# A change to a kernel

A Trainium2 kernel in Tile. Each change is traced through the code before it is run; then its result is given, and at the end why.

## The inputs

From the reference program:

~~~python
D_MODEL = 1024
BATCH = 1
SEQ = 512
DEPTH = 2
HEAD_DIM = 64
SWA_Q_HEADS = 8
SWA_KV_HEADS = 2
SWA_G = SWA_Q_HEADS // SWA_KV_HEADS
DSA_Q_HEADS = 8
DSA_KV_HEADS = 1
DSA_G = DSA_Q_HEADS // DSA_KV_HEADS
IDX_HEADS = 8
IDX_DIM = 32
TOPK_MAX = 256
WINDOW = 128
BLOCK = 128
ROPE_THETA = 10000.0
PLE_DIM = 256
MIX_WIDTH = (SWA_Q_HEADS + DSA_Q_HEADS) * HEAD_DIM
D_FF = -(-(8 * D_MODEL) // (3 * 256)) * 256
DN_ALPHA = (2 * DEPTH) ** 0.25
DN_BETA = (8 * DEPTH) ** -0.25
LN_EPS = 1e-5
NEG = -1e30
IN_SIZES = (SWA_Q_HEADS * HEAD_DIM, SWA_KV_HEADS * HEAD_DIM, SWA_KV_HEADS * HEAD_DIM,
            DSA_Q_HEADS * HEAD_DIM, DSA_KV_HEADS * HEAD_DIM, DSA_KV_HEADS * HEAD_DIM,
            IDX_HEADS * IDX_DIM, IDX_DIM, IDX_HEADS)
IN_COLS = sum(IN_SIZES)
kernel_name = "hymba_swa_sink_dsa_deepnorm_ple"
_drawn_inputs = setup_inputs
def setup_inputs(seed: int = 0) -> dict:
    key = jax.random.key(seed)
    ks = jax.random.split(key, 20)
    nrm = lambda k, shape, scale: jax.random.normal(k, shape, jnp.float32) * scale
    L = DEPTH
    offs = jax.random.randint(ks[2], (BATCH, 1), 0, 1024)
    positions = (offs + jnp.arange(SEQ)[None, :]).astype(jnp.int32)
    return {
        "x": nrm(ks[0], (BATCH, SEQ, D_MODEL), 1.0),
        "p": nrm(ks[1], (DEPTH, BATCH, SEQ, PLE_DIM), 1.0),
        "positions": positions,
        "ln_in_g": 1.0 + nrm(ks[3], (D_MODEL,), 0.02),
        "ln_in_b": nrm(ks[4], (D_MODEL,), 0.02),
        "w_in": nrm(ks[5], (L, D_MODEL, IN_COLS), D_MODEL ** -0.5),
        "attn_sinks": nrm(ks[6], (L, SWA_Q_HEADS), 0.5),
        "idx_k_g": 1.0 + nrm(ks[7], (L, IDX_DIM), 0.02),
        "idx_k_b": nrm(ks[8], (L, IDX_DIM), 0.02),
        "w_o": nrm(ks[9], (L, MIX_WIDTH, D_MODEL), DN_BETA * MIX_WIDTH ** -0.5),
        "ln1_g": 1.0 + nrm(ks[10], (L, D_MODEL), 0.02),
        "ln1_b": nrm(ks[11], (L, D_MODEL), 0.02),
        "w_gu": nrm(ks[12], (L, D_MODEL, 2 * D_FF), D_MODEL ** -0.5),
        "w_down": nrm(ks[13], (L, D_FF, D_MODEL), DN_BETA * D_FF ** -0.5),
        "w_pg": nrm(ks[14], (L, D_MODEL, D_MODEL), D_MODEL ** -0.5),
        "w_pp": nrm(ks[15], (L, PLE_DIM, D_MODEL), DN_BETA * PLE_DIM ** -0.5),
        "ln2_g": 1.0 + nrm(ks[16], (L, D_MODEL), 0.02),
        "ln2_b": nrm(ks[17], (L, D_MODEL), 0.02),
    }
def setup_inputs(seed=0):
    import zlib
    import numpy as np
    out = dict(_drawn_inputs(seed))
    spreads = {}
    factors = {'ln_in_g': 2.79, 'attn_sinks': 22.689, 'idx_k_g': 8.0, 'idx_k_b': 8.0, 'ln_in_b': 2.898}
    for name, (base, spread) in spreads.items():
        noise = np.random.default_rng([zlib.crc32(name.encode()), seed]).standard_normal(out[name].shape)
        drawn = base * np.exp(spread * noise) if base else spread * noise
        out[name] = __import__('jax').numpy.asarray(drawn.astype(out[name].dtype))
    for name, factor in factors.items():
        out[name] = (out[name] * factor).astype(out[name].dtype)
    return out
~~~

## The kernel

This version passes the check below. Parts that the changes do not touch are left out, as marked.

~~~python
import math
from contextlib import ExitStack
import numpy as np
import concourse.bass as bass
import concourse.tile as tile
from concourse import mybir
from concourse._compat import with_exitstack
F32 = mybir.dt.float32
F32R = mybir.dt.float32r
I32 = mybir.dt.int32
AF = mybir.ActivationFunctionType
OP = mybir.AluOpType
L = 2
S = 512
D = 1024
NT = S // 128
KT = D // 128
HD = 64
NH = 8
IH = 8
ID = 32
TOPK = 128
FF = 2816
PD = 256
EPS = 1e-5
ALPHA = (2 * L) ** 0.25
NEG = -1e30
TAKEN = -3e38
THETA = 10000.0
QA, KA, QB, KB, QI, NIN = 0, 512, 768, 1280, 1408, 1704
NSLOT, NTMP = 28, 12
D_GI, D_K, D_Q, AHEAD = 8.0, 7.0, 7.0, 2
IDX_PACE, NSTART, R_MAIN, R_TOP = 1.2, 2, 0.6, 1e-3
QS = [("a", 0), ("a", 1), ("b", 0), ("b", 1)]
class Order:
    def __init__(self):
        self.now = 0.0
        self.held = []
    def later(self, delay, fn):
        self.held.append((self.now + delay, fn))
    def tick(self, cost):
        self.now += cost
        while self.held and self.held[0][0] <= self.now:
            self.held.pop(0)[1]()
    def flush(self):
        while self.held:
            self.held.pop(0)[1]()
    def run(self, *streams):
        live = [[0.0, n, g, r] for n, (g, r) in enumerate(streams)]
        while live:
            live.sort(key=lambda e: e[:2])
# ... lines 52 to 66 left out
def hybrid_kernel(ctx: ExitStack, tc: tile.TileContext, x, p, positions, ln_in_g, ln_in_b, w_in,
# ... lines 68 to 70 left out
    PE, V, A, G, SP = nc.tensor, nc.vector, nc.scalar, nc.gpsimd, nc.sync
    const = ctx.enter_context(tc.tile_pool(name="const", bufs=1))
    wst = ctx.enter_context(tc.tile_pool(name="wst", bufs=3))
    wsp = ctx.enter_context(tc.tile_pool(name="wsp", bufs=5))
    slots = ctx.enter_context(tc.tile_pool(name="slots", bufs=NSLOT))
    tmp = ctx.enter_context(tc.tile_pool(name="tmp", bufs=NTMP))
    small = ctx.enter_context(tc.tile_pool(name="small", bufs=4))
    psum = ctx.enter_context(tc.tile_pool(name="psum", bufs=1, space=bass.MemoryType.PSUM))
    order = Order()
    def bank(tag, bufs, dt=F32):
        return psum.tile([128, 512], dt, name="bank", tag="bank", bufs=8)
    def acc():
        return bank("acc", 4)
    def slot(dt=F32R):
        return slots.tile([128, 512], dt, name="slot", tag="slot")
    def t2k(dt=F32):
        return tmp.tile([128, 512], dt, name="t2k", tag="t2k")
    def sm(n, name):
        return small.tile([128, n], F32, name=name, tag=name)
    def bcast_row(dst, src_ap, off, n):
        SP.dma_start(dst, bass.AP(tensor=src_ap.tensor, offset=src_ap.offset + off, ap=[[0, 128], [1, n]]))
    xt = []
    for t in range(NT):
        xt.append(const.tile([128, D], F32, name=f"x{t}"))
    def load_x(t):
        SP.dma_start(xt[t], x[0, t * 128:(t + 1) * 128, :])
    load_x(0)
    posi = const.tile([128, NT], I32, name="posi")
    SP.dma_start(posi, bass.AP(tensor=positions.tensor, offset=positions.offset, ap=[[1, 128], [128, NT]]))
    invf = const.tile([128, 48], F32, name="invf")
    bcast_row(invf, inv_freq, 0, 48)
    gb = {}
    def load_gb(key, g_ap, b_ap, off):
        g_t = const.tile([128, D], F32, name="lng", tag="lng")
        b_t = const.tile([128, D], F32, name="lnb", tag="lnb")
        bcast_row(g_t, g_ap, off, D)
        bcast_row(b_t, b_ap, off, D)
        gb[key] = (g_t, b_t)
    load_gb("in", ln_in_g, ln_in_b, 0)
    load_x(1)
    wq = []
    def plan(a, *cols, extra=False):
        wq.append((a, cols, extra))
    def rows(w, k, a, c0, c1):
        return w[k * 128:(k + a) * 128, c0:c1]
    GROUPS = ((0, 6), (6, FF // 256))
    for l in range(L):
        for k in range(0, KT, 2):
            plan(2, rows(w_in[l], k, 2, QI, NIN))
        for k in range(0, KT, 2):
            plan(2, rows(w_in[l], k, 2, KA, KA + 256), rows(w_in[l], k, 2, KB, KB + 128))
        for c in (QA, QA + 256, QB, QB + 256):
            for k in range(0, KT, 4):
                plan(4, rows(w_in[l], k, 4, c, c + 256))
        for k0 in (0, 4):
            for h in range(2):
                for k in range(k0, k0 + 4, 2):
                    plan(2, rows(w_o[l], k, 2, h * 512, (h + 1) * 512))
        for lo, hi in GROUPS:
            for f in range(lo, hi):
                for c in (f * 256, FF + f * 256):
                    for k in range(0, KT, 4):
                        plan(4, rows(w_gu[l], k, 4, c, c + 256))
            for h in range(2):
                for f in range(lo, hi):
                    plan(2, rows(w_down[l], 2 * f, 2, h * 512, (h + 1) * 512))
        for h in range(2):
            for k in range(0, KT, 2):
                plan(2, rows(w_pg[l], k, 2, h * 512, (h + 1) * 512), extra=h == 1)
            plan(2, rows(w_pp[l], 0, 2, h * 512, (h + 1) * 512), extra=h == 1)
    wst_live, w_live = {}, {}
    W_AHEAD, ST_AHEAD = 5, 3
    wpos = dict(dma=0, split=0, use=0, room=W_AHEAD)
    def w_pump():
        while True:
            go = False
            if wpos["dma"] < len(wq) and wpos["dma"] < wpos["split"] + ST_AHEAD:
                a, cols, _ = wq[wpos["dma"]]
                n = sum(ap.shape[1] for ap in cols)
                st = wst.tile([128, 1024], F32, name="wst", tag="wst")
                sv = st[:, :a * n].rearrange("p (a n) -> p a n", a=a)
                o = 0
                for ap in cols:
                    SP.dma_start(sv[:, :, o:o + ap.shape[1]], ap.rearrange("(a p) n -> p a n", p=128))
                    o += ap.shape[1]
                wst_live[wpos["dma"]] = st
                wpos["dma"] += 1
                go = True
            if wpos["split"] < wpos["dma"] and (wpos["room"] or wq[wpos["split"]][2]):
                i = wpos["split"]
                a, cols, extra = wq[i]
                n = sum(ap.shape[1] for ap in cols)
                st = wst_live.pop(i)
                if extra:
                    w = [[slot() for _ in range(a)] for _ in range(2)]
                    for k in range(a):
                        A.copy(w[0][k], st[:, k * n:(k + 1) * n])
                        V.tensor_tensor(w[1][k], st[:, k * n:(k + 1) * n], w[0][k], OP.subtract)
                    w_live[i] = w
                else:
                    wpos["room"] -= 1
                    w = wsp.tile([128, 2, 1024], F32R, name="wsp", tag="wsp")
                    A.copy(w[:, 0, :a * n], st[:, :a * n])
                    G.tensor_tensor(w[:, 1, :a * n], st[:, :a * n], w[:, 0, :a * n], OP.subtract)
                    w = w[:, :, :a * n].rearrange("p s (a n) -> p s a n", a=a)
                    w_live[i] = [[w[:, r, k] for k in range(a)] for r in range(2)]
                wpos["split"] += 1
                go = True
            if not go:
                return
    def w_take():
        i = wpos["use"]
        wpos["use"] += 1
        assert i in w_live, (i, wpos)
        return w_live.pop(i)
    def w_rel():
        wpos["room"] += 1
        w_pump()
    w_pump()
    load_x(2)
    load_x(3)
    def mm3(o, sh, sl, mh, ml, start, stop):
        PE.matmul(o, sh, mh, start=start, stop=False)
        PE.matmul(o, sh, ml, start=False, stop=False)
        PE.matmul(o, sl, mh, start=False, stop=stop)
    jp = const.tile([128, 128], I32, name="jp")
    G.iota(jp, pattern=[[1, 128]], base=0, channel_multiplier=-1)
    idf = const.tile([128, 128], F32, name="idf")
    V.tensor_scalar(idf, jp, 0.0, None, op0=OP.is_equal)
    idr = const.tile([128, 128], F32R, name="idr")
    V.tensor_copy(idr, idf)
    causal = const.tile([128, S], F32, name="causal")
    G.memset(causal[:, :S - 128], 0.0)
    V.tensor_scalar(causal[:, S - 128:], jp, 0.0, NEG, op0=OP.is_gt, op1=OP.mult)
    win = const.tile([128, 256], F32, name="win")
    V.tensor_scalar(win[:, :128], jp, 0.0, NEG, op0=OP.is_le, op1=OP.mult)
    V.tensor_copy(win[:, 128:], causal[:, S - 128:])
    sink = const.tile([128, L, NH], F32, name="sink")
    bcast_row(sink.rearrange("p a b -> p (a b)"), attn_sinks, 0, L * NH)
    ikg = const.tile([128, L, ID], F32, name="ikg")
    ikb = const.tile([128, L, ID], F32, name="ikb")
    bcast_row(ikg.rearrange("p a b -> p (a b)"), idx_k_g, 0, L * ID)
    bcast_row(ikb.rearrange("p a b -> p (a b)"), idx_k_b, 0, L * ID)
    def rstd_of(var, n=1):
        v = sm(n, f"lnv{n}")
        s = sm(n, f"lns{n}")
        t = sm(n, f"lnt{n}")
        V.tensor_scalar(v, var, EPS, None, op0=OP.add)
        V.tensor_scalar(t.bitcast(I32), v.bitcast(I32), 1, None, op0=OP.logical_shift_right)
        V.tensor_scalar(s.bitcast(I32), t.bitcast(I32), -1.0, float(0x5F3759DF), op0=OP.mult, op1=OP.add)
        for _ in range(3):
            if n == 1:
                V.scalar_tensor_tensor(t, s, s, v, op0=OP.mult, op1=OP.mult)
            else:
                V.tensor_tensor(t, s, s, OP.mult)
                V.tensor_tensor(t, t, v, OP.mult)
            V.tensor_scalar(t, t, -0.5, 1.5, op0=OP.mult, op1=OP.add)
            V.tensor_tensor(s, s, t, OP.mult)
        return s
    stats = {}
    def ln_stats(t, h):
        if h == 0:
            stats[t] = small.tile([128, 2, 6], F32, name="bst", tag="bst")
        V.bn_stats(stats[t][:, h, :], xt[t][:, h * 512:(h + 1) * 512])
    def ln_apply(t, key, last=False):
        g_t, b_t = gb[key]
        mv = sm(2, "bmv")
        V.bn_aggr(mv, stats.pop(t))
        rs = rstd_of(mv[:, 1:2])
        nm = sm(1, "lnm")
        V.scalar_tensor_tensor(nm, mv[:, 0:1], -1.0, rs, op0=OP.mult, op1=OP.mult)
        c = slice(512, D)
        A.activation(xt[t][:, c], xt[t][:, c], AF.Identity, bias=nm, scale=rs)
        c = slice(0, 512)
        V.scalar_tensor_tensor(xt[t][:, c], xt[t][:, c], mv[:, 0:1], g_t[:, c], op0=OP.subtract, op1=OP.mult)
        V.scalar_tensor_tensor(xt[t][:, c], xt[t][:, c], rs, b_t[:, c], op0=OP.mult, op1=OP.add)
        if last:
            SP.dma_start(out[0, t * 128:(t + 1) * 128, c], xt[t][:, c])
        c = slice(512, D)
        V.tensor_tensor(xt[t][:, c], xt[t][:, c], g_t[:, c], OP.mult)
        (V if last else G).tensor_tensor(xt[t][:, c], xt[t][:, c], b_t[:, c], OP.add)
        if last:
            SP.dma_start(out[0, t * 128:(t + 1) * 128, c], xt[t][:, c])
    fh = const.tile([128, KT, S], F32R, name="fh")
    fl = const.tile([128, KT, S], F32R, name="fl")
    def to_features(t):
        ts = slice(t * 128, (t + 1) * 128)
        for j in range(KT // 4):
            ps = bank("tp", 2)
            for i in range(4):
                k = 4 * j + i
                PE.transpose(ps[:, i * 128:(i + 1) * 128], xt[t][:, k * 128:(k + 1) * 128], idf)
            pv = ps.rearrange("p (a n) -> p a n", a=4)
            A.copy(fh[:, 4 * j:4 * j + 4, ts], pv)
            V.tensor_tensor(fl[:, 4 * j:4 * j + 4, ts], pv, fh[:, 4 * j:4 * j + 4, ts], OP.subtract)
    def ln_in(t):
        for h in range(2):
            ln_stats(t, h)
        ln_apply(t, "in")
    ln_in(0)
    ln_in(1)
    posf = const.tile([128, NT], F32, name="posf")
    V.tensor_copy(posf, posi)
    cos64 = const.tile([128, NT, 64], F32, name="cos64")
    sin64 = const.tile([128, NT, 64], F32, name="sin64")
    cos32 = const.tile([128, NT, 32], F32, name="cos32")
    sin32 = const.tile([128, NT, 32], F32, name="sin32")
    def split_bits(v, bits):
        e = math.floor(math.log2(abs(v)))
        q = 2.0 ** (e - bits + 1)
        return math.floor(v / q) * q
    def rotary():
        n = NT * 48
        ang, kk, aa = t2k(), t2k(), t2k()
        a3 = ang[:, :n].rearrange("p (t f) -> p t f", t=NT)
        V.tensor_tensor(a3, posf[:, :, None].to_broadcast([128, NT, 48]),
                        invf[:, None, :].to_broadcast([128, NT, 48]), OP.mult)
        magic = 1.5 * 2.0 ** 23
        for period, bits, terms in ((2 * math.pi * 4096, 7, 6), (2 * math.pi, 11, 4)):
            V.tensor_scalar(kk[:, :n], ang[:, :n], 1.0 / period, magic, op0=OP.mult, op1=OP.add)
            V.tensor_scalar(kk[:, :n], kk[:, :n], magic, None, op0=OP.subtract)
            rest = period
            for i in range(terms):
                c = split_bits(rest, bits) if i < terms - 1 else float(np.float32(rest))
                rest -= c
                V.scalar_tensor_tensor(ang[:, :n], kk[:, :n], -c, ang[:, :n], op0=OP.mult, op1=OP.add)
        lim = 3.1415925
        V.tensor_scalar(ang[:, :n], ang[:, :n], lim, -lim, op0=OP.min, op1=OP.max)
        V.tensor_scalar(kk[:, :n], ang[:, :n], -1.0, None, op0=OP.mult)
        V.tensor_tensor(kk[:, :n], kk[:, :n], ang[:, :n], OP.max)
        V.tensor_scalar(kk[:, :n], kk[:, :n], -1.0, math.pi / 2, op0=OP.mult, op1=OP.add)
        A.activation(aa[:, :n], ang[:, :n], AF.Sin)
        A.activation(kk[:, :n], kk[:, :n], AF.Sin)
        s3 = aa[:, :n].rearrange("p (t f) -> p t f", t=NT)
        c3 = kk[:, :n].rearrange("p (t f) -> p t f", t=NT)
        for c_t, s_t, f0, h in ((cos64, sin64, 0, 32), (cos32, sin32, 32, 16)):
            V.tensor_copy(c_t[:, :, :h], c3[:, :, f0:f0 + h])
            V.tensor_copy(c_t[:, :, h:], c3[:, :, f0:f0 + h])
            V.tensor_copy(s_t[:, :, h:], s3[:, :, f0:f0 + h])
            V.tensor_scalar(s_t[:, :, :h], s3[:, :, f0:f0 + h], -1.0, None, op0=OP.mult)
    rotary()
    ln_in(2)
    ln_in(3)
    def rope(src, t, n, d, hi, lo, dup, each=False):
        h = d // 2
        c_t, s_t = (cos64, sin64) if d == 64 else (cos32, sin32)
        if each:
            c_t, s_t = c_t[:, t:t + n], s_t[:, t:t + n]
        else:
            c_t, s_t = (q[:, t, None, :].to_broadcast([128, n, d]) for q in (c_t, s_t))
        t1 = t2k()[:, :n * d].rearrange("p (n d) -> p n d", n=n)
        t2 = t2k()[:, :n * d].rearrange("p (n d) -> p n d", n=n)
        V.tensor_tensor(t1, src, c_t, OP.mult)
        V.tensor_tensor(t2[:, :, :h], src[:, :, h:], s_t[:, :, :h], OP.mult)
        V.tensor_tensor(t2[:, :, h:], src[:, :, :h], s_t[:, :, h:], OP.mult)
        V.tensor_tensor(t1, t1, t2, OP.add)
        s = t1 if dup == 1 else t1[:, :, None, :].to_broadcast([128, n, dup, d])
        A.copy(hi, s)
        G.tensor_tensor(lo, s, hi, OP.subtract)
    def turn(dst, src, n):
        ps = bank("tp", 2, F32R)
        for i in range(n):
            PE.transpose(ps[:, i * 128:(i + 1) * 128], src[:, i * 128:(i + 1) * 128], idr)
        A.copy(dst, ps[:, :n * 128])
    ALL = ((0, 1), (2, 3))
    TAIL = ((0, 1), (2,), (3,))
    def tok(t):
        return slice(t * 128, (t + 1) * 128)
    def from_f(t, k):
        return fh[:, k, tok(t)], fl[:, k, tok(t)]
    def take(n):
        return [w_take() for _ in range(n)]
    def project(ws, n, blocks, lhs, done, last, nk=KT):
        a = nk // len(ws)
        ps = [acc() for _ in blocks]
        for k in range(nk):
            wh, wl = (ws[k // a][r][k % a] for r in range(2))
            for i, t in enumerate(blocks):
                xh, xl = lhs(t, k)
                mm3(ps[i][:, :n], xh, xl, wh, wl, k == 0, k == nk - 1)
            if last and k % a == a - 1:
                w_rel()
            yield 3 * len(blocks) * 0.218 * n / 512
        for i, t in enumerate(blocks):
            done(t, ps[i])
    for l in range(L):
# ... lines 357 to 361 left out
        def gi_out(t, ps):
# ... lines 363 to 371 left out
            if t > 0:
                wi[t] = small.tile([128, IH], F32, name="wi", tag="wi", bufs=4)
# ... lines 374 to 389 left out
            def turns():
                if u == 1:
                    turn(kiT[:, t0 * 128:(t + 1) * 128], ks, 2)
                    ready.add(("ki", t0))
                for j, q in enumerate(qs):
                    qiT[t, j] = slot()
                    turn(qiT[t, j], q, 4)
                ready.add(("i", t))
                order.tick(0.6)
# ... lines 399 to 411 left out
            def turns():
                for c0, n, ks in kss:
                    pt = bank("tp", 2, F32R)
                    for i in range(2 * n):
                        PE.transpose(pt[:, i * 128:(i + 1) * 128], ks[:, i * 128:(i + 1) * 128], idr)
                    for i in range(2 * n):
                        A.copy(kT[c0 + i // 2, i % 2][:, tok(t)], pt[:, i * 128:(i + 1) * 128])
                ready.add(("k", t))
                order.tick(0.4)
            order.later(D_K, turns)
        def q_out(kind, g):
            def f(t, ps):
                qs = slot()
                qv = qs.rearrange("p (n s d) -> p n s d", n=4, s=2)
                rope(ps[:, :256].rearrange("p (n d) -> p n d", n=4), t, 4, HD, qv[:, :, 0], qv[:, :, 1], 1)
                def turns():
                    qo = slot()
                    turn(qo, qs, 4)
                    qT[kind, t, g] = qo
                    ready.add((kind, t, g))
                    order.tick(0.3)
                order.later(D_Q, turns)
            return f
        def wait(*keys):
            while not all(k in ready for k in keys):
                yield None
        def index():
            for t in range(1, NT):
                yield from wait(("i", t), *[("ki", b) for b in range(0, t + 1, 2)])
                nk = (t + 1) * 128
                work[t] = const.tile([128, nk], F32, name=f"work{t}", tag=f"work{t}")
# ... lines 443 to 452 left out
        def topk():
            for t in range(1, NT):
                yield from wait(("w", t))
                w = work[t]
                for _ in range(TOPK // 8):
                    m8 = sm(8, "m8")
                    V.max(m8, w)
                    V.match_replace(w, m8, w, TAKEN)
                    yield 1e-3
                V.tensor_scalar(w, w, TAKEN / 2, NEG, op0=OP.is_gt, op1=OP.mult)
                ready.add(("s", t))
        def scores(kind, t, g, st):
            if kind == "a":
                k0, nk, c = max(0, t - 1) * 128, (256 if t else 128), g
                mask = win if t else win[:, 128:]
                yield from wait((kind, t, g), *[("k", b) for b in range(max(2, t + 1))])
            else:
                k0, nk, c = 0, (t + 1) * 128, 2
                yield from wait((kind, t, g), *[("k", b) for b in range(max(2, t + 1))], *[("s", t)] * (t > 0))
                mask = work[t] if t else causal[:, S - 128:]
            nn = max(nk, 256)
            per = 512 // nn
            mx, ng, sums = sm(4, "mx"), sm(4, "ng"), sm(4, "sums")
            es = []
            for j in range(4):
                if j % per == 0:
                    ps, e = bank("sc", 2), t2k()
                o = j % per * nn
                for s in range(2):
                    PE.matmul(ps[:, o:o + nn], qT[kind, t, g][:, j * 128:(j + 1) * 128], kT[c, s][:, k0:k0 + nn],
                              start=(s == 0), stop=(s == 1))
                es.append(e[:, o:o + nk])
                V.tensor_tensor_reduce(es[j], ps[:, o:o + nk], mask, HD ** -0.5, -3e38, op0=OP.add, op1=OP.max,
                                       accum_out=mx[:, j:j + 1])
                yield 0.44 * nn / 512
            if kind == "a":
                sk = sink[:, l, 4 * g:4 * g + 4]
                V.tensor_tensor(mx, mx, sk, OP.max)
            V.tensor_scalar(ng, mx, -1.0, None, op0=OP.mult)
            for j in range(4):
                A.activation(es[j], es[j], AF.Exp, bias=ng[:, j:j + 1], scale=1.0, accum_out=sums[:, j:j + 1])
            if kind == "a":
                ek = sm(4, "ek")
                V.tensor_tensor(ek, sk, ng, OP.add)
                A.activation(ek, ek, AF.Exp)
                V.tensor_tensor(sums, sums, ek, OP.add)
            V.reciprocal(sums, sums)
            rb = small.tile([128, 256], F32, name="rb", tag="rb", bufs=3)
            V.tensor_copy(rb.rearrange("p (j d) -> p j d", j=4), sums[:, :, None].to_broadcast([128, 4, 64]))
            st.extend([es, rb, k0 // 128, nk // 128])
        def values(kind, t, g, st):
            es, rb, b0, nb = st
            c = g if kind == "a" else 2
            o = acc()[:, :256].rearrange("p (a n) -> p a n", a=2)
            pts = {}
            if kind == "b":
                yield from wait("x read")
            def pv(b):
                for u in range(2):
                    f = 64 + 128 * c - 64 * u
                    PE.matmul(o, vt[b0 + b][:, f:f + 128], pts[b][:, u], start=b == 0 and u == 0,
                              stop=b == nb - 1 and u == 1)
            for b in range(nb):
                ps = bank("tp", 2)
                for j in range(4):
                    PE.transpose(ps[:, j * 128:(j + 1) * 128], es[j][:, b * 128:(b + 1) * 128], idf)
                pt = t2k()
                A.copy(pt, ps)
                pts[b] = pt.rearrange("p (a u n) -> p u a n", a=2, u=2)
                yield 0.44
                if b:
                    pv(b - 1)
                    yield 0.87
            pr = bank("tp", 2)
            for a in range(2):
                PE.transpose(pr[:, a * 128:(a + 1) * 128], rb[:, a * 128:(a + 1) * 128], idf)
            tt = t2k()
            rr, of = (tt[:, i * 256:(i + 1) * 256].rearrange("p (a n) -> p a n", a=2) for i in range(2))
            A.copy(rr, pr[:, :256].rearrange("p (a n) -> p a n", a=2))
            yield 0.44
            pv(nb - 1)
            yield 0.87
            V.tensor_tensor(of, o, rr, OP.mult)
            if kind == "a":
                m = ma[t, g] = slot().rearrange("p (s a n) -> p s a n", s=2, a=2)
                hi, lo = m[:, 0], m[:, 1]
            else:
                k = 4 + 2 * g
                hi, lo = fh[:, k:k + 2, tok(t)], fl[:, k:k + 2, tok(t)]
            A.copy(hi, of)
            G.tensor_tensor(lo, of, hi, OP.subtract)
            ready.add(("m" + kind, t, g))
        units = [("a", t, g) for g in range(2) for t in range(NT)] + [("b", t, g) for t in range(NT) for g in range(2)]
        def attention():
            st = {}
            for i in range(len(units) + AHEAD):
# ... lines 549 to 554 left out
                while gs:
                    none = True
                    for g in list(gs):
                        try:
                            c = next(g)
                        except StopIteration:
                            gs.remove(g)
                            none = False
                            continue
                        if c is not None:
                            none = False
                            yield c
                    if none:
                        yield None
        def res_out(h, scale, norm=None, stat=False):
            c = slice(h * 512, (h + 1) * 512)
            def f(t, ps):
                if scale is None:
                    V.tensor_tensor(xt[t][:, c], ps, xt[t][:, c], OP.add)
                else:
                    V.scalar_tensor_tensor(xt[t][:, c], xt[t][:, c], scale, ps, op0=OP.mult, op1=OP.add)
                if stat:
                    ln_stats(t, h)
                if norm is not None:
                    ln_apply(t, norm)
            return f
        def from_ma(t, k):
            m = ma[t, k // 2]
            return m[:, 0, k % 2], m[:, 1, k % 2]
        def queries(kind, g):
            ws = take(2)
            for b in ALL:
                yield from project(ws, 256, b, from_f, q_out(kind, g), b is ALL[-1])
        def start():
            ws = take(4)
            for t in range(NT):
                if l == 0 or t == 3:
                    to_features(t)
                    yield 0.9
                yield from project(ws, 296, (t,), from_f, gi_out, t == 3)
            ws = take(4)
            for b in ALL:
                yield from project(ws, 384, b, from_f, kv_out, b is ALL[-1])
            for q in QS[:NSTART]:
                yield from queries(*q)
        def rest():
            for q in QS[NSTART:]:
                yield from queries(*q)
            ready.add("x read")
            yield from wait(*[("ma", t, g) for t in range(NT) for g in range(2)])
            for h in range(2):
                ws = take(2)
                for b in ALL:
                    yield from project(ws, 512, b, from_ma, res_out(h, ALPHA), b is ALL[-1], 4)
        order.run((start(), 1.0), (index(), 1.0))
        order.run((rest(), R_MAIN), (attention(), 1.0), (topk(), R_TOP))
# ... lines 611 to 613 left out
        def last_o():
            for b in TAIL:
                for h in range(2):
                    yield from project(wo[h], 512, b, lambda t, k: from_f(t, k + 4),
                                       res_out(h, None, ("1", l) if h == 1 else None, True), b is TAIL[-1], 4)
# ... lines 619 to 651 left out
        for gi, (lo, hi) in enumerate(GROUPS):
# ... lines 653 to 684 left out
        for b in TAIL:
            for h in range(2):
# ... lines 687 to 691 left out
                pq = [bank("sc", 2) for _ in b]
                for k in range(KT):
                    w = ws[k // 2]
                    for i, t in enumerate(b):
                        mm3(ps[i], *from_f(t, k), w[0][k % 2], w[1][k % 2], k == 0, k == KT - 1)
                    if b is TAIL[-1] and h == 0 and k % 2 == 1:
                        w_rel()
                for k in range(2):
                    w = ws[4]
                    for i, t in enumerate(b):
                        mm3(pq[i], pT[k][0][:, tok(t)], pT[k][1][:, tok(t)], w[0][k], w[1][k], k == 0, k == 1)
                if b is TAIL[-1] and h == 0:
                    w_rel()
                for i, t in enumerate(b):
                    a = t2k()
                    A.activation(a, ps[i], AF.Sigmoid)
                    V.tensor_tensor(a, pq[i], a, OP.mult)
                    V.tensor_tensor(xt[t][:, c], xt[t][:, c], a, OP.add)
                    ln_stats(t, h)
                    if h == 1:
                        ln_apply(t, ("2", l), l == L - 1)
            if l < L - 1 and b == (2,):
                to_features(0)
                to_features(1)
        if l < L - 1:
            to_features(2)
_INS = ["x", "p", "positions", "ln_in_g", "ln_in_b", "w_in", "attn_sinks", "idx_k_g", "idx_k_b", "w_o",
        "ln1_g", "ln1_b", "w_gu", "w_down", "w_pg", "w_pp", "ln2_g", "ln2_b"]
def kernel(**inputs):
    import concourse.bacc as _bacc
    from concourse.bass_utils import run_bass_kernel_spmd as _run
    nc = _bacc.Bacc("TRN2", target_bir_lowering=False, num_devices=1)
    arrays, args = {}, []
    ins = [(n, np.ascontiguousarray(np.asarray(inputs[n]))) for n in _INS]
    inv = np.concatenate([THETA ** -(np.arange(h, dtype=np.float32) / np.float32(h)).astype(np.float64)
                          for h in (HD // 2, ID // 2)]).astype(np.float32)
    for name, a in ins + [("inv_freq", inv)]:
        arrays[f"in_{name}_dram"] = a
        args.append(nc.dram_tensor(f"in_{name}_dram", a.shape, mybir.dt.from_np(a.dtype), kind="ExternalInput").ap())
    o = nc.dram_tensor("out_0_dram", (1, S, D), F32, kind="ExternalOutput").ap()
    with tile.TileContext(nc) as tc:
        hybrid_kernel(tc, *args, o)
    r = _run(nc, [arrays], core_ids=[0])
    return r.results[0]["out_0_dram"]
~~~

## The check

Each version is built for the chip and then run in the instruction-level simulator with its race detector on. The run must end, and the outputs must be finite and agree with the reference within bounds. A version can fail by a data race, a semaphore race, a deadlock, NaN or inf, wrong values, a read of memory that it has not written, or a refusal by the build. The simulator fills memory that was never written with NaN and refuses most reads of bytes that still belong to an earlier tile. Tile gives a tile its slot at its first write; tiles of one tag take their slots in the order in which the code first writes them, while other ready work may be reordered; a deadlock over slots is found when the kernel is built.

## Change 1, to the kernel above

~~~diff
--- before.py
+++ after.py
@@ -29,8 +29,10 @@
 THETA = 10000.0
 QA, KA, QB, KB, QI, NIN = 0, 512, 768, 1280, 1408, 1704
 NSLOT, NTMP = 28, 12
-D_GI, D_K, D_Q, AHEAD = 8.0, 7.0, 7.0, 2
-IDX_PACE, NSTART, R_MAIN, R_TOP = 1.2, 2, 0.6, 1e-3
+D_GI, D_K, D_Q, AHEAD = 10.0, 9.0, 9.0, 2
+IDX_PACE, NSTART, R_MAIN, R_TOP = 1.2, 2, 0.7, 1e-3
+ACT_T = (1, 2, 3)
+LO_V = ()
 QS = [("a", 0), ("a", 1), ("b", 0), ("b", 1)]
 class Order:
     def __init__(self):
@@ -86,7 +88,7 @@
     def t2k(dt=F32):
         return tmp.tile([128, 512], dt, name="t2k", tag="t2k")
     def sm(n, name):
-        return small.tile([128, n], F32, name=name, tag=name)
+        return small.tile([128, n], F32, name=name, tag=name, bufs=1 if name[-1] == "3" else 4)
     def bcast_row(dst, src_ap, off, n):
         SP.dma_start(dst, bass.AP(tensor=src_ap.tensor, offset=src_ap.offset + off, ap=[[0, 128], [1, n]]))
     xt = []
@@ -107,18 +109,17 @@
         bcast_row(b_t, b_ap, off, D)
         gb[key] = (g_t, b_t)
     load_gb("in", ln_in_g, ln_in_b, 0)
-    load_x(1)
     wq = []
-    def plan(a, *cols, extra=False):
-        wq.append((a, cols, extra))
+    def plan(a, *cols, extra=False, lo=None):
+        wq.append((a, cols, extra, lo or G))
     def rows(w, k, a, c0, c1):
         return w[k * 128:(k + a) * 128, c0:c1]
     GROUPS = ((0, 6), (6, FF // 256))
     for l in range(L):
         for k in range(0, KT, 2):
-            plan(2, rows(w_in[l], k, 2, QI, NIN))
+            plan(2, rows(w_in[l], k, 2, QI, NIN), lo=V if (l, k) in LO_V else G)
         for k in range(0, KT, 2):
-            plan(2, rows(w_in[l], k, 2, KA, KA + 256), rows(w_in[l], k, 2, KB, KB + 128))
+            plan(2, rows(w_in[l], k, 2, KA, KA + 256), rows(w_in[l], k, 2, KB, KB + 128), lo=V if (l, k + 8) in LO_V else G)
         for c in (QA, QA + 256, QB, QB + 256):
             for k in range(0, KT, 4):
                 plan(4, rows(w_in[l], k, 4, c, c + 256))
@@ -141,11 +142,11 @@
     wst_live, w_live = {}, {}
     W_AHEAD, ST_AHEAD = 5, 3
     wpos = dict(dma=0, split=0, use=0, room=W_AHEAD)
-    def w_pump():
+    def w_pump(n=99):
         while True:
             go = False
-            if wpos["dma"] < len(wq) and wpos["dma"] < wpos["split"] + ST_AHEAD:
-                a, cols, _ = wq[wpos["dma"]]
+            if wpos["dma"] < n and wpos["dma"] < len(wq) and wpos["dma"] < wpos["split"] + ST_AHEAD:
+                a, cols, _, _ = wq[wpos["dma"]]
                 n = sum(ap.shape[1] for ap in cols)
                 st = wst.tile([128, 1024], F32, name="wst", tag="wst")
                 sv = st[:, :a * n].rearrange("p (a n) -> p a n", a=a)
@@ -158,7 +159,7 @@
                 go = True
             if wpos["split"] < wpos["dma"] and (wpos["room"] or wq[wpos["split"]][2]):
                 i = wpos["split"]
-                a, cols, extra = wq[i]
+                a, cols, extra, lo = wq[i]
                 n = sum(ap.shape[1] for ap in cols)
                 st = wst_live.pop(i)
                 if extra:
@@ -171,7 +172,7 @@
                     wpos["room"] -= 1
                     w = wsp.tile([128, 2, 1024], F32R, name="wsp", tag="wsp")
                     A.copy(w[:, 0, :a * n], st[:, :a * n])
-                    G.tensor_tensor(w[:, 1, :a * n], st[:, :a * n], w[:, 0, :a * n], OP.subtract)
+                    lo.tensor_tensor(w[:, 1, :a * n], st[:, :a * n], w[:, 0, :a * n], OP.subtract)
                     w = w[:, :, :a * n].rearrange("p s (a n) -> p s a n", a=a)
                     w_live[i] = [[w[:, r, k] for k in range(a)] for r in range(2)]
                 wpos["split"] += 1
@@ -186,6 +187,8 @@
     def w_rel():
         wpos["room"] += 1
         w_pump()
+    w_pump(2)
+    load_x(1)
     w_pump()
     load_x(2)
     load_x(3)
@@ -207,32 +210,40 @@
     V.tensor_copy(win[:, 128:], causal[:, S - 128:])
     sink = const.tile([128, L, NH], F32, name="sink")
     bcast_row(sink.rearrange("p a b -> p (a b)"), attn_sinks, 0, L * NH)
+    nsink = const.tile([128, L, NH], F32, name="nsink")
+    V.tensor_scalar(nsink, sink, -1.0, None, op0=OP.mult)
     ikg = const.tile([128, L, ID], F32, name="ikg")
     ikb = const.tile([128, L, ID], F32, name="ikb")
     bcast_row(ikg.rearrange("p a b -> p (a b)"), idx_k_g, 0, L * ID)
     bcast_row(ikb.rearrange("p a b -> p (a b)"), idx_k_b, 0, L * ID)
-    def rstd_of(var, n=1):
+    def tok(t):
+        return slice(t * 128, (t + 1) * 128)
+    def rstd_of(var, n=1, scale=None):
         v = sm(n, f"lnv{n}")
         s = sm(n, f"lns{n}")
         t = sm(n, f"lnt{n}")
-        V.tensor_scalar(v, var, EPS, None, op0=OP.add)
-        V.tensor_scalar(t.bitcast(I32), v.bitcast(I32), 1, None, op0=OP.logical_shift_right)
-        V.tensor_scalar(s.bitcast(I32), t.bitcast(I32), -1.0, float(0x5F3759DF), op0=OP.mult, op1=OP.add)
+        if scale is None:
+            V.tensor_scalar(v, var, EPS, None, op0=OP.add)
+        else:
+            V.tensor_scalar(v, var, scale, EPS, op0=OP.mult, op1=OP.add)
+        V.tensor_scalar(s.bitcast(I32), v.bitcast(I32), -0.5, float(0x5F3759DF), op0=OP.mult, op1=OP.add)
+        V.tensor_scalar(v, v, -0.5, None, op0=OP.mult)
         for _ in range(3):
             if n == 1:
                 V.scalar_tensor_tensor(t, s, s, v, op0=OP.mult, op1=OP.mult)
             else:
                 V.tensor_tensor(t, s, s, OP.mult)
                 V.tensor_tensor(t, t, v, OP.mult)
-            V.tensor_scalar(t, t, -0.5, 1.5, op0=OP.mult, op1=OP.add)
-            V.tensor_tensor(s, s, t, OP.mult)
+            V.scalar_tensor_tensor(s, t, 1.5, s, op0=OP.add, op1=OP.mult)
         return s
+    fh = const.tile([128, KT, S], F32R, name="fh")
+    fl = const.tile([128, KT, S], F32R, name="fl")
     stats = {}
     def ln_stats(t, h):
         if h == 0:
             stats[t] = small.tile([128, 2, 6], F32, name="bst", tag="bst")
         V.bn_stats(stats[t][:, h, :], xt[t][:, h * 512:(h + 1) * 512])
-    def ln_apply(t, key, last=False):
+    def ln_apply(t, key, last=False, add=None):
         g_t, b_t = gb[key]
         mv = sm(2, "bmv")
         V.bn_aggr(mv, stats.pop(t))
@@ -248,11 +259,22 @@
             SP.dma_start(out[0, t * 128:(t + 1) * 128, c], xt[t][:, c])
         c = slice(512, D)
         V.tensor_tensor(xt[t][:, c], xt[t][:, c], g_t[:, c], OP.mult)
-        (V if last else G).tensor_tensor(xt[t][:, c], xt[t][:, c], b_t[:, c], OP.add)
+        (add or (V if last else G)).tensor_tensor(xt[t][:, c], xt[t][:, c], b_t[:, c], OP.add)
         if last:
             SP.dma_start(out[0, t * 128:(t + 1) * 128, c], xt[t][:, c])
-    fh = const.tile([128, KT, S], F32R, name="fh")
-    fl = const.tile([128, KT, S], F32R, name="fl")
+    def ln_sums(t, sums, key, scr, add=None):
+        g_t, b_t = gb[key]
+        nm, var = sm(1, "lnm"), sm(1, "lnvar")
+        V.tensor_scalar(nm, sums[:, 0:1], sums[:, 1:2], -1.0 / D, op0=OP.add, op1=OP.mult)
+        A.activation(scr[:, :, tok(t)].bitcast(F32), xt[t].rearrange("p (a n) -> p a n", a=KT), AF.Square,
+                     bias=nm, accum_out=var)
+        V.scalar_tensor_tensor(xt[t], xt[t], nm, g_t, op0=OP.add, op1=OP.mult)
+        rs = rstd_of(var, scale=1.0 / D)
+        c = slice(0, 512)
+        V.scalar_tensor_tensor(xt[t][:, c], xt[t][:, c], rs, b_t[:, c], op0=OP.mult, op1=OP.add)
+        c = slice(512, D)
+        A.activation(xt[t][:, c], xt[t][:, c], AF.Copy, scale=rs)
+        (add or G).tensor_tensor(xt[t][:, c], xt[t][:, c], b_t[:, c], OP.add)
     def to_features(t):
         ts = slice(t * 128, (t + 1) * 128)
         for j in range(KT // 4):
@@ -263,12 +285,29 @@
             pv = ps.rearrange("p (a n) -> p a n", a=4)
             A.copy(fh[:, 4 * j:4 * j + 4, ts], pv)
             V.tensor_tensor(fl[:, 4 * j:4 * j + 4, ts], pv, fh[:, 4 * j:4 * j + 4, ts], OP.subtract)
-    def ln_in(t):
-        for h in range(2):
-            ln_stats(t, h)
-        ln_apply(t, "in")
+    def ln_in(*ts):
+        n = len(ts)
+        g_t, b_t = gb["in"]
+        mv = small.tile([128, n, 2], F32, name="imv", tag=f"imv{n}", bufs=1)
+        for i, t in enumerate(ts):
+            for h in range(2):
+                ln_stats(t, h)
+            V.bn_aggr(mv[:, i], stats.pop(t))
+        rs = rstd_of(mv[:, :, 1], n)
+        nm = sm(n, f"inm{n}")
+        V.tensor_tensor(nm, mv[:, :, 0], rs, OP.mult)
+        V.tensor_scalar(nm, nm, -1.0, None, op0=OP.mult)
+        for i, t in enumerate(ts):
+            c = slice(512, D)
+            A.activation(xt[t][:, c], xt[t][:, c], AF.Identity, bias=nm[:, i:i + 1], scale=rs[:, i:i + 1])
+            c = slice(0, 512)
+            V.scalar_tensor_tensor(xt[t][:, c], xt[t][:, c], mv[:, i, 0:1], g_t[:, c], op0=OP.subtract, op1=OP.mult)
+            V.scalar_tensor_tensor(xt[t][:, c], xt[t][:, c], rs[:, i:i + 1], b_t[:, c], op0=OP.mult, op1=OP.add)
+            c = slice(512, D)
+            V.tensor_tensor(xt[t][:, c], xt[t][:, c], g_t[:, c], OP.mult)
+            (V if t == 0 else G).tensor_tensor(xt[t][:, c], xt[t][:, c], b_t[:, c], OP.add)
     ln_in(0)
-    ln_in(1)
+    ln_in(1, 2, 3)
     posf = const.tile([128, NT], F32, name="posf")
     V.tensor_copy(posf, posi)
     cos64 = const.tile([128, NT, 64], F32, name="cos64")
@@ -283,34 +322,31 @@
         n = NT * 48
         ang, kk, aa = t2k(), t2k(), t2k()
         a3 = ang[:, :n].rearrange("p (t f) -> p t f", t=NT)
-        V.tensor_tensor(a3, posf[:, :, None].to_broadcast([128, NT, 48]),
+        G.tensor_tensor(a3, posf[:, :, None].to_broadcast([128, NT, 48]),
                         invf[:, None, :].to_broadcast([128, NT, 48]), OP.mult)
         magic = 1.5 * 2.0 ** 23
         for period, bits, terms in ((2 * math.pi * 4096, 7, 6), (2 * math.pi, 11, 4)):
-            V.tensor_scalar(kk[:, :n], ang[:, :n], 1.0 / period, magic, op0=OP.mult, op1=OP.add)
-            V.tensor_scalar(kk[:, :n], kk[:, :n], magic, None, op0=OP.subtract)
+            G.tensor_scalar(kk[:, :n], ang[:, :n], 1.0 / period, magic, op0=OP.mult, op1=OP.add)
+            G.tensor_scalar(kk[:, :n], kk[:, :n], magic, 1.0, op0=OP.subtract, op1=OP.mult)
             rest = period
             for i in range(terms):
                 c = split_bits(rest, bits) if i < terms - 1 else float(np.float32(rest))
                 rest -= c
-                V.scalar_tensor_tensor(ang[:, :n], kk[:, :n], -c, ang[:, :n], op0=OP.mult, op1=OP.add)
+                G.scalar_tensor_tensor(ang[:, :n], kk[:, :n], -c, ang[:, :n], op0=OP.mult, op1=OP.add)
         lim = 3.1415925
-        V.tensor_scalar(ang[:, :n], ang[:, :n], lim, -lim, op0=OP.min, op1=OP.max)
-        V.tensor_scalar(kk[:, :n], ang[:, :n], -1.0, None, op0=OP.mult)
-        V.tensor_tensor(kk[:, :n], kk[:, :n], ang[:, :n], OP.max)
-        V.tensor_scalar(kk[:, :n], kk[:, :n], -1.0, math.pi / 2, op0=OP.mult, op1=OP.add)
+        G.tensor_scalar(ang[:, :n], ang[:, :n], lim, -lim, op0=OP.min, op1=OP.max)
         A.activation(aa[:, :n], ang[:, :n], AF.Sin)
-        A.activation(kk[:, :n], kk[:, :n], AF.Sin)
+        A.activation(kk[:, :n], ang[:, :n], AF.Sin, scale=0.5)
+        G.tensor_tensor(kk[:, :n], kk[:, :n], kk[:, :n], OP.mult)
+        G.tensor_scalar(kk[:, :n], kk[:, :n], -2.0, 1.0, op0=OP.mult, op1=OP.add)
         s3 = aa[:, :n].rearrange("p (t f) -> p t f", t=NT)
         c3 = kk[:, :n].rearrange("p (t f) -> p t f", t=NT)
         for c_t, s_t, f0, h in ((cos64, sin64, 0, 32), (cos32, sin32, 32, 16)):
-            V.tensor_copy(c_t[:, :, :h], c3[:, :, f0:f0 + h])
-            V.tensor_copy(c_t[:, :, h:], c3[:, :, f0:f0 + h])
-            V.tensor_copy(s_t[:, :, h:], s3[:, :, f0:f0 + h])
-            V.tensor_scalar(s_t[:, :, :h], s3[:, :, f0:f0 + h], -1.0, None, op0=OP.mult)
+            G.tensor_copy(c_t[:, :, :h], c3[:, :, f0:f0 + h])
+            G.tensor_copy(c_t[:, :, h:], c3[:, :, f0:f0 + h])
+            G.tensor_copy(s_t[:, :, h:], s3[:, :, f0:f0 + h])
+            G.tensor_scalar(s_t[:, :, :h], s3[:, :, f0:f0 + h], -1.0, 0.0, op0=OP.mult, op1=OP.add)
     rotary()
-    ln_in(2)
-    ln_in(3)
     def rope(src, t, n, d, hi, lo, dup, each=False):
         h = d // 2
         c_t, s_t = (cos64, sin64) if d == 64 else (cos32, sin32)
@@ -333,9 +369,7 @@
             PE.transpose(ps[:, i * 128:(i + 1) * 128], src[:, i * 128:(i + 1) * 128], idr)
         A.copy(dst, ps[:, :n * 128])
     ALL = ((0, 1), (2, 3))
-    TAIL = ((0, 1), (2,), (3,))
-    def tok(t):
-        return slice(t * 128, (t + 1) * 128)
+    TAIL = ((0,), (1,), (2,), (3,))
     def from_f(t, k):
         return fh[:, k, tok(t)], fl[:, k, tok(t)]
     def take(n):
@@ -472,7 +506,7 @@
                 mask = work[t] if t else causal[:, S - 128:]
             nn = max(nk, 256)
             per = 512 // nn
-            mx, ng, sums = sm(4, "mx"), sm(4, "ng"), sm(4, "sums")
+            ng, sums = sm(4, "ng"), sm(4, "sums")
             es = []
             for j in range(4):
                 if j % per == 0:
@@ -482,15 +516,14 @@
                     PE.matmul(ps[:, o:o + nn], qT[kind, t, g][:, j * 128:(j + 1) * 128], kT[c, s][:, k0:k0 + nn],
                               start=(s == 0), stop=(s == 1))
                 es.append(e[:, o:o + nk])
-                V.tensor_tensor_reduce(es[j], ps[:, o:o + nk], mask, HD ** -0.5, -3e38, op0=OP.add, op1=OP.max,
-                                       accum_out=mx[:, j:j + 1])
+                V.tensor_tensor_reduce(es[j], ps[:, o:o + nk], mask, -HD ** -0.5, 3e38, op0=OP.add, op1=OP.min,
+                                       accum_out=ng[:, j:j + 1])
                 yield 0.44 * nn / 512
             if kind == "a":
                 sk = sink[:, l, 4 * g:4 * g + 4]
-                V.tensor_tensor(mx, mx, sk, OP.max)
-            V.tensor_scalar(ng, mx, -1.0, None, op0=OP.mult)
+                V.tensor_tensor(ng, ng, nsink[:, l, 4 * g:4 * g + 4], OP.min)
             for j in range(4):
-                A.activation(es[j], es[j], AF.Exp, bias=ng[:, j:j + 1], scale=1.0, accum_out=sums[:, j:j + 1])
+                A.activation(es[j], es[j], AF.Exp, bias=ng[:, j:j + 1], scale=-1.0, accum_out=sums[:, j:j + 1])
             if kind == "a":
                 ek = sm(4, "ek")
                 V.tensor_tensor(ek, sk, ng, OP.add)
@@ -498,7 +531,7 @@
                 V.tensor_tensor(sums, sums, ek, OP.add)
             V.reciprocal(sums, sums)
             rb = small.tile([128, 256], F32, name="rb", tag="rb", bufs=3)
-            V.tensor_copy(rb.rearrange("p (j d) -> p j d", j=4), sums[:, :, None].to_broadcast([128, 4, 64]))
+            G.tensor_copy(rb.rearrange("p (j d) -> p j d", j=4), sums[:, :, None].to_broadcast([128, 4, 64]))
             st.extend([es, rb, k0 // 128, nk // 128])
         def values(kind, t, g, st):
             es, rb, b0, nb = st
@@ -569,14 +602,17 @@
         def res_out(h, scale, norm=None, stat=False):
             c = slice(h * 512, (h + 1) * 512)
             def f(t, ps):
-                if scale is None:
+                if stat:
+                    if h == 0:
+                        stats[t] = sm(2, "lnsum")
+                    V.tensor_tensor_reduce(xt[t][:, c], ps, xt[t][:, c], 1.0, 0.0, op0=OP.add, op1=OP.add,
+                                           accum_out=stats[t][:, h:h + 1])
+                elif scale is None:
                     V.tensor_tensor(xt[t][:, c], ps, xt[t][:, c], OP.add)
                 else:
                     V.scalar_tensor_tensor(xt[t][:, c], xt[t][:, c], scale, ps, op0=OP.mult, op1=OP.add)
-                if stat:
-                    ln_stats(t, h)
                 if norm is not None:
-                    ln_apply(t, norm)
+                    ln_sums(t, stats.pop(t), norm, fh)
             return f
         def from_ma(t, k):
             m = ma[t, k // 2]
@@ -588,6 +624,8 @@
         def start():
             ws = take(4)
             for t in range(NT):
+                if l == 0 and t == 1:
+                    pass
                 if l == 0 or t == 3:
                     to_features(t)
                     yield 0.9
@@ -706,10 +744,18 @@
                     a = t2k()
                     A.activation(a, ps[i], AF.Sigmoid)
                     V.tensor_tensor(a, pq[i], a, OP.mult)
-                    V.tensor_tensor(xt[t][:, c], xt[t][:, c], a, OP.add)
-                    ln_stats(t, h)
-                    if h == 1:
-                        ln_apply(t, ("2", l), l == L - 1)
+                    if l == L - 1:
+                        V.tensor_tensor(xt[t][:, c], xt[t][:, c], a, OP.add)
+                        ln_stats(t, h)
+                        if h == 1:
+                            ln_apply(t, ("2", l), l == L - 1)
+                    else:
+                        if h == 0:
+                            stats[t] = sm(2, "lnsum")
+                        V.tensor_tensor_reduce(xt[t][:, c], xt[t][:, c], a, 1.0, 0.0, op0=OP.add, op1=OP.add,
+                                               accum_out=stats[t][:, h:h + 1])
+                        if h == 1:
+                            ln_sums(t, stats.pop(t), ("2", l), fl)
             if l < L - 1 and b == (2,):
                 to_features(0)
                 to_features(1)
@@ -729,7 +775,7 @@
         arrays[f"in_{name}_dram"] = a
         args.append(nc.dram_tensor(f"in_{name}_dram", a.shape, mybir.dt.from_np(a.dtype), kind="ExternalInput").ap())
     o = nc.dram_tensor("out_0_dram", (1, S, D), F32, kind="ExternalOutput").ap()
-    with tile.TileContext(nc) as tc:
+    with tile.TileContext(nc, schedule_with_timeline_sim=True) as tc:
         hybrid_kernel(tc, *args, o)
     r = _run(nc, [arrays], core_ids=[0])
     return r.results[0]["out_0_dram"]
~~~

### Trace

1. Inventory in diff order.
   - Delays D_GI, D_K and D_Q and R_MAIN change; ACT_T and LO_V are new; `sm` gives one buffer to tags ending in "3".
   - `load_x(1)` moves behind `w_pump(2)`; `wq` entries become 4-tuples; `w_pump` gains parameter `n`.
   - `nsink` is added, `tok` moves up, `rstd_of` is rewritten, `fh`/`fl` are created earlier, and `ln_sums` and a batched `ln_in` are new.
   - The rotary work moves to GpSimd with a new cosine, and TAIL becomes four single blocks.
   - The `scores` signs flip, the `rb` copy moves to GpSimd, and `res_out` and the layer tail use accumulated sums.
   - Timeline scheduling is switched on.

2. `w_pump(n=99)` assigns `n = sum(...)` inside its own loop. Does the shadowing stop the weight stream? A layer plans 4+4+8+8+44+22+10 = 100 entries, 200 in all. On `w_pump(2)` the first trip has 0 < 2, then n = 592/2 = 296, so the limit is gone and the pump fills as before: five splits and three staged loads, dma = 8. The following `w_pump()` finds dma = split + 3 and room 0, and returns. Only timing is lost.

3. Now dma >= 99. A call from `w_rel` starts with n = 99, so the load branch is skipped. But room is 1 and split < dma (three ahead), so the split branch runs and sets n to 256, 296, 384 or 512. The next trip tests dma < n with dma at most 200, and loading resumes. Extra entries split without room and set n to 512. At dma = 98 the load branch itself sets n. `assert i in w_live` is therefore no more exposed than before. All three unpackings of the tuple match: four names in each branch, and `wq[...][2]` is still `extra`.

4. `lo=V if ... in LO_V` with LO_V empty gives G. `lo or G` gives G elsewhere. G is bound before `plan` runs.

5. `nsink`: `bcast_row(sink...)` is traced before the Vector read, so Tile orders it. All 16 columns are written.

6. `rstd_of`: the integer seed was const - (v>>1), now const - 0.5*v over the integer view. Both go through fp32, so they differ only by rounding near 1.6e9, which three Newton steps absorb. Then v becomes -0.5v, t = s*s*(-0.5v), and s = (t + 1.5)*s, the usual step. The seed reads v before the in-place rewrite on the same engine, and Tile supplies that dependency. With `scale` given, v = var/D + EPS.

7. `ln_in(0)`: mv is [128,1,2], `mv[:, :, 1]` is [128,1], and the n == 1 path takes s as a per-partition scalar. `ln_in(1, 2, 3)`: mv is [128,3,2], and each `bn_aggr` writes `mv[:, i]`, two values. Tags lnv3, lns3, lnt3 and inm3 have one buffer; are they reused while live? The printed code has a single n = 3 call, so no second tile waits on them. `bst` has four buffers and each is consumed at once. nm = -(mean*rs), as the Identity bias needs. All of x1..x3 is loaded before this in the trace.

8. Rotary on GpSimd: every operand (`posf`, `invf`, t2k tiles, and the `cos64`, `sin64`, `cos32` and `sin32` tables) is SBUF, so the PSUM ban is not touched. These Pool instructions are all partition-aligned, and Tile adds the waits between those that touch the same tiles. The magic-number rounding keeps mult then add, and `subtract magic, mult 1.0` is exact. Sine takes ang within ±3.1415925. Cosine is 1 - 2*sin(ang/2)^2: Sin with scale 0.5 into kk, squared, times -2 plus 1. kk is fully written before being read, and both halves of each table are written. `G.scalar_tensor_tensor` is a new engine and op pair; the Trainium skill does not say that it is illegal, and this leaves some build risk.

9. `scores`: es = -(s+mask)/8 and ng = min(es) = -max. The mask of -1e30 becomes +1.25e29, larger than any live entry and below the 3e38 initial value. Exp with scale -1 and bias ng gives exp(score - max), and masked entries give 0. For kind "a", min(ng, -sink) = -max(max, sink), and `ek` = exp(sink + ng) is at most 1. Each ng column is written for j = 0..3 before use. `mx` has no reader left. The GpSimd `rb` copy reads `sums` in SBUF.

10. `res_out` with stat: for t = 0, h = 0 allocates `lnsum` and writes column 0; h = 1 writes column 1, then `ln_sums` pops it. TAIL visits h = 0 then h = 1 inside each single block, through t = 3, so both columns are always written. In `ln_sums`, nm = (s0+s1)*(-1/D). Square with bias nm accumulates the sum of (x-mean)^2. Then x = (x+nm)*g; the first half becomes x*rs + b, and the second x*rs by Copy, then + b. This equals the LayerNorm. The Square reads xt before the in-place rewrite, an overlap Tile tracks.

11. Scratch: does `fh[:, :, tok(t)]` still hold needed data? In `last_o`, both halves for block t read `from_f(t, k + 4)` in columns tok(t) before `done` at h = 1, and other blocks use other columns. At the layer tail `fl[:, :, tok(t)]` gets the squares after both h passes of block t; `to_features(0)` and `to_features(1)` follow b == (2,), and 2 and 3 come later. The `fh` and `fl` features are rebuilt in program order by `to_features` wherever that is printed; the rebuild after `last_o` lies in left-out lines. Shapes match: [128,8,128] on both sides.

12. The scratch is written through `.bitcast(F32)` into a float32r tile that matmuls read later. The bytes they read are rewritten by `A.copy(fh...)` and the subtract into `fl`. A builder check over every writer of that tile could object; the Trainium skill does not say.

13. Slots with longer delays: one query projection costs 8*3*2*0.218/2 = 5.2, so delays of 7 and 9 both hold about two projections, four `qs` slots. `run`, `attention`, `index`, `gi_out` and `kv_out` are partly left out, so exact interleaving is not claimed. TAIL with single blocks asks for fewer PSUM banks at a time.

14. Space grows by a few 32-byte tiles: nsink, lnvar, lnsum, inm, imv, lnv3, lns3 and lnt3, less mx. The total cannot be formed from the printed lines.

15. No printed line produces a race, an unwritten read or a numeric error. The riskiest new access is the Square scratch in `fh`/`fl`, closed by single-block TAIL with h = 1 as last reader and by `to_features` rewriting both. Residual risk is build refusal, from the float32 writer, the Pool op or space. The forecast is a pass.

Verdict before the run: it passes the check (chance of passing: 77 in 100).

### Result

The version was refused by the build.

~~~text
ValueError: I-232: Engine Pool is invalid for TensorScalarPtr instruction. Must be DVE. A scalar_tensor_tensor runs only on the Vector engine (DVE), and the compiler refuses the program. Use nc.vector.scalar_tensor_tensor
  line 779, in kernel: hybrid_kernel(tc, *args, o)
  line 349, in hybrid_kernel: rotary()
  line 335, in rotary: G.scalar_tensor_tensor(ang[:, :n], kk[:, :n], -c, ang[:, :n], op0=OP.mult, op1=OP.add)
~~~

## Trying a fix

Step 8 named this build risk. I-232 refuses `G.scalar_tensor_tensor` at line 335 of `rotary`, an instruction allowed only on DVE. The repair here forms `ang - c * kk` from accepted Pool instructions; splitting it keeps the work on GpSimd. `aa` is free until the first Sin. No other printed `G.scalar_tensor_tensor` exists.

~~~diff
--- before.py
+++ after.py
@@ -333,5 +333,6 @@
                 c = split_bits(rest, bits) if i < terms - 1 else float(np.float32(rest))
                 rest -= c
-                G.scalar_tensor_tensor(ang[:, :n], kk[:, :n], -c, ang[:, :n], op0=OP.mult, op1=OP.add)
+                G.tensor_scalar(aa[:, :n], kk[:, :n], -c, 0.0, op0=OP.mult, op1=OP.add)
+                G.tensor_tensor(ang[:, :n], aa[:, :n], ang[:, :n], OP.add)
         lim = 3.1415925
         G.tensor_scalar(ang[:, :n], ang[:, :n], lim, -lim, op0=OP.min, op1=OP.max)
~~~

The two-operation immediate form already built at earlier Pool lines, and Pool `tensor_tensor` is used throughout. Short constants times small integer `kk` stay exact; only the last small term can round before its add. `aa` takes its slot earlier, but only three of twelve are used here. The remaining risks are a later refusal of the float32 scratch writes into `fh` or `fl`, another Pool operation, or space. A pass is more likely than not. Chance of passing: 74 in 100.

The patched version was refused by the build.

~~~text
DOES NOT COMPILE: [INTERNAL_ERROR] [NCC_INLA001] Unhandled exception with message: === BIR verification failed ===
Reason: Instruction output is consumed by FP32r matmult I-289 but is not rounded to FP32r
Instruction: I-2952
Opcode: Activation
Instruction Source: (Activation: I-2952)Source Kernel "kernel:"File "kernel.py",line 269
Output index: 0
Argument AP:
Access Pattern: [[4096,128],[512,8],[1,128]]
Offset: 0
Memory Location: {fh_147}@SB<0,46560>(128x16384)#Internal DebugInfo: <fh_147||[128, 8, 512]>
[cut]
~~~

### A second try, on top of the first

The first fault is gone: the Pool split built, and a fault it hid now shows, the float32 risk named in step 12. The message is cut after its reason. Activation I-2952, line 269, writes 8 runs of 128 elements at offset 0 of `fh_147`, which is the Square scratch of `ln_sums` for block 0. Change 1 views `scr` as float32 there, while `fh` is read by FP32r matmult I-289. The refusal concerns this writer of that tile, although `to_features` rewrites the bytes later. The repair has to make this writer produce rounded FP32r. Dropping the view does so, as the `A.copy` into `fh` already does, and cures the `fl` call of the layer tail through the same line. A separate scratch would cost space or `tmp` slots.

~~~diff
--- before.py
+++ after.py
@@ -267,5 +267,5 @@
         nm, var = sm(1, "lnm"), sm(1, "lnvar")
         V.tensor_scalar(nm, sums[:, 0:1], sums[:, 1:2], -1.0 / D, op0=OP.add, op1=OP.mult)
-        A.activation(scr[:, :, tok(t)].bitcast(F32), xt[t].rearrange("p (a n) -> p a n", a=KT), AF.Square,
+        A.activation(scr[:, :, tok(t)], xt[t].rearrange("p (a n) -> p a n", a=KT), AF.Square,
                      bias=nm, accum_out=var)
         V.scalar_tensor_tensor(xt[t], xt[t], nm, g_t, op0=OP.add, op1=OP.mult)
~~~

Both scratch targets then receive FP32r outputs, so the verifier's stated reason no longer applies. Their shape, slots and order stay the same, and `var` remains float32. If the accumulation took rounded squares, the small errors over 1024 terms would barely move the variance. The other risk is a further refusal behind this one, since the message stops at its first finding. No other printed float32 view writes a float32r tile, so a pass is likely. Chance of passing: 84 in 100.

The patched version passed the check.

The run confirms the two patches together; the patched version was not run on a chip. No run tested the second alone. They cure both faults for the check. The rotary arithmetic that change 1 moved stays on GpSimd, at one more Pool instruction per term, and the Square scratch stays in `fh` and `fl`, now stored as FP32r. Keeping that one operation on `V` would mend the first place, and a float32 scratch tile of its own the second, if space were freed for it.

## Why change 1 failed

Two rules decide the case, and both come from the build's messages. A `scalar_tensor_tensor` runs on the Vector engine and on no other. An activation's output into a tile that an FP32r matmul consumes has to be rounded to FP32r. The second refusal concerned a scratch write into `fh`. The second try says that `to_features` rewrites those bytes later, but the rewrite of `fh` after `last_o` lies in left-out lines. That the patched version passed fits such a rewrite, since the printed layer tail reads `fh` through `from_f` again. A rewrite of that kind does not satisfy the verifier.

Before the change, the operation stood on `V` in `rotary()`, and its other printed calls still do. The two periods have 6 and 4 terms, so the changed source asked for ten such instructions on Pool. The layer normalisation took its statistics through `V.bn_stats` and wrote no scratch. The printed writers of `fh` and `fl` stored straight into float32r views. Neither refusal depends on schedule or data.

On a chip. The build refuses this version, so no program exists and nothing reaches a chip.

The trace in hindsight. Step 8 picked out the right instruction, "`G.scalar_tensor_tensor` is a new engine and op pair", and left it as "some build risk". The absence of a known ban was taken too nearly as permission. The printed passing kernel gave a hint but no proof: it uses `G` for `iota`, `memset` and `tensor_tensor`, and every printed `scalar_tensor_tensor` is on `V`.

Step 12 described the second fault, "A builder check over every writer of that tile could object", and left it open. The second build did object, at the `fh` call. Both risks stood in step 15 as "Residual risk", yet the forecast stayed a pass.

Step 13 mislabels its number. 8*3*2*0.218/2 = 5.2 is the cost of one pair of blocks. A query projection runs two pairs from `ALL`, so it costs about 10.5. Delays of 7 and 9 each span about two pairs, so the four `qs` slots stand, but not "two projections".

Step 14 counts `nsink` among the 32-byte tiles. It holds `L * NH` = 16 float32 values, which is 64 bytes per partition. Space was no obstacle, since the patched version built.

To carry over. When a change moves arithmetic from `nc.vector` to `nc.gpsimd`, check each operation by name for support on Pool, besides checking that operands are in SBUF. `scalar_tensor_tensor` is Vector only: keep it on `nc.vector`, or form the same result on Pool from operations that it accepts, here `tensor_scalar` and `tensor_tensor`. When a float32r tile that matmuls read is borrowed as scratch for an activation, write it as float32r too: the build refuses such a writer otherwise, even one whose bytes are rewritten before use.
